# A change to a kernel

A Trainium2 kernel in Tile for eight cores. Each change is traced through the code before it is run; then its result is given, and at the end why.

## The inputs

From the reference program:

~~~python
D_MODEL = 1024
BATCH = 1
SEQ = 256
DEPTH = 1
HEAD_DIM = 64
N_DIFF_HEADS = D_MODEL // HEAD_DIM // 2
DIFF_QK_DIM = HEAD_DIM // 2
N_DIL_HEADS = D_MODEL // HEAD_DIM // 2
N_HEADS_TOTAL = N_DIFF_HEADS + N_DIL_HEADS
MIX_WIDTH = N_HEADS_TOTAL * HEAD_DIM
DIL_PATTERNS = ((128, 1), (512, 4), (2048, 16))
Q_BLOCK = 128
N_EXPERTS = 32
TOP_K = 4
D_FF = D_MODEL
SWIGLU_LIMIT = 7.0
SWIGLU_ALPHA = 1.702
MOE_BLOCK = 256
NORM_EPS = 1e-5
DIFF_Q_COLS = N_DIFF_HEADS * 2 * DIFF_QK_DIM
DIFF_K_COLS = N_DIFF_HEADS * 2 * DIFF_QK_DIM
DIFF_V_COLS = N_DIFF_HEADS * HEAD_DIM
DIL_Q_COLS = N_DIL_HEADS * HEAD_DIM
DIL_K_COLS = N_DIL_HEADS * HEAD_DIM
DIL_V_COLS = N_DIL_HEADS * HEAD_DIM
IN_COLS = DIFF_Q_COLS + DIFF_K_COLS + DIFF_V_COLS + DIL_Q_COLS + DIL_K_COLS + DIL_V_COLS
kernel_name = "hybrid_diffattn_dilated_moe_block"
_drawn_inputs = setup_float32
def setup_float32(seed: int = 0) -> dict:
    key = jax.random.key(0)
    ks = jax.random.split(key, 18)
    f32 = jnp.float32
    nrm = lambda k, shape, scale: jax.random.normal(k, shape, f32) * scale
    return {
        "x": nrm(ks[0], (BATCH, SEQ, D_MODEL), 1.0),
        "attn_norm_w": 1.0 + nrm(ks[1], (DEPTH, D_MODEL), 0.02),
        "w_in": nrm(ks[2], (DEPTH, D_MODEL, IN_COLS), D_MODEL ** -0.5),
        "diff_lambda_q1": nrm(ks[3], (DEPTH, DIFF_QK_DIM), 0.1),
        "diff_lambda_k1": nrm(ks[4], (DEPTH, DIFF_QK_DIM), 0.1),
        "diff_lambda_q2": nrm(ks[5], (DEPTH, DIFF_QK_DIM), 0.1),
        "diff_lambda_k2": nrm(ks[6], (DEPTH, DIFF_QK_DIM), 0.1),
        "diff_subln_w": 1.0 + nrm(ks[7], (DEPTH, HEAD_DIM), 0.02),
        "w_out": nrm(ks[8], (DEPTH, MIX_WIDTH, D_MODEL), MIX_WIDTH ** -0.5),
        "ffn_norm_w": 1.0 + nrm(ks[9], (DEPTH, D_MODEL), 0.02),
        "router_w": nrm(ks[10], (DEPTH, D_MODEL, N_EXPERTS), D_MODEL ** -0.5),
        "router_b": nrm(ks[11], (DEPTH, N_EXPERTS), 0.01),
        "w_gate_up": nrm(ks[12], (DEPTH, N_EXPERTS, D_MODEL, 2 * D_FF), D_MODEL ** -0.5),
        "b_gate_up": nrm(ks[13], (DEPTH, N_EXPERTS, 2 * D_FF), 0.01),
        "w_down": nrm(ks[14], (DEPTH, N_EXPERTS, D_FF, D_MODEL), D_FF ** -0.5),
        "b_down": nrm(ks[15], (DEPTH, N_EXPERTS, D_MODEL), 0.01),
        "final_norm_w": 1.0 + nrm(ks[16], (D_MODEL,), 0.02),
    }
def setup_float32(seed=0):
    import zlib
    import numpy as np
    out = dict(_drawn_inputs(seed))
    spreads = {}
    factors = {'b_gate_up': 8.0, 'b_down': 8.0, 'final_norm_w': 2.858}
    for name, (base, spread) in spreads.items():
        noise = np.random.default_rng([zlib.crc32(name.encode()), seed]).standard_normal(out[name].shape)
        drawn = base * np.exp(spread * noise) if base else spread * noise
        out[name] = __import__('jax').numpy.asarray(drawn.astype(out[name].dtype))
    for name, factor in factors.items():
        out[name] = (out[name] * factor).astype(out[name].dtype)
    return out
def setup_inputs():
    return {k: jnp.asarray(v).astype(jnp.bfloat16) for k, v in setup_float32(0).items()}
~~~

## The kernel

This version passes the check below.

~~~python
import math
import ml_dtypes
import numpy as np
import concourse.bass as bass
import concourse.tile as tile
from concourse import mybir
F32 = mybir.dt.float32
BF16 = mybir.dt.bfloat16
F16 = mybir.dt.float16
ACT = mybir.ActivationFunctionType
ALU = mybir.AluOpType
AX = mybir.AxisListType
ENG = mybir.EngineType
FB_ENG = (ENG.PE, ENG.DVE, ENG.Activation, ENG.Pool, ENG.SP)
SYNC_DEP = mybir.DependencyInfo(mybir.DependencyClass.Sync, mybir.DependencyReason.DATA)
CORES = ("core_a", "core_b", "hbm")
D = 1024
T = 256
NE_LOC = 4
SLOTS = 64
XTRA = T - SLOTS
NBUF = 15
PIECES = ((0, 512), (512, 768), (768, 1024))
LATE = 6
OWN = ((0, 64), (512, 32), (768, 32))
EPS = 1e-5
LIMIT = 7.0
ALPHA = 1.702
NEG = -1e30
LAM_INIT = 0.8 - 0.6 * math.exp(0.0)
def input_shard_spec():
    return {
        "w_out": (None, None, CORES),
        "router_w": (None, CORES, None),
        "w_gate_up": (None, CORES, None, None),
        "b_gate_up": (None, CORES, None),
        "w_down": (None, CORES, None, None),
        "b_down": (None, CORES, None),
    }
def _tables():
    q = np.arange(128)[:, None]
    slopes = 2.0 ** (-8.0 * np.arange(1, 17) / 16)
    bias = np.zeros((8, 128, 512), np.float32)
    d = q + 128 - np.arange(256)[None, :]
    ok = d >= 0
    m = (ok & (d <= 128)).astype(np.float64) + (ok & (d % 4 == 0)) + (ok & (d % 16 == 0))
    lnm = np.log(np.maximum(m, 1))
    for c in range(8):
        bias[c, :, 0:256] = np.where(ok, -slopes[2 * c] * d, NEG)
        bias[c, :, 256:512] = np.where(m > 0, -slopes[2 * c + 1] * d + lnm, NEG)
    tri = (np.arange(128)[:, None] < np.arange(128)[None, :]).astype(np.float32)
    iota = np.broadcast_to(np.arange(2 * SLOTS) % SLOTS - 256.0, (128, 2 * SLOTS))
    cb = np.concatenate([np.eye(128), tri, iota], axis=1).astype(ml_dtypes.bfloat16)
    cb2 = np.broadcast_to(np.arange(SLOTS, T) - 256.0, (128, XTRA)).astype(ml_dtypes.bfloat16)
    return cb, bias, cb2
def kernel(tc, ins, outs):
    nc = tc.nc
    out = outs[0]
    cb_np, bias_np, cb2_np = _tables()
    cb_d = nc.inline_tensor(cb_np, name="c_bf")
    cb2_d = nc.inline_tensor(np.ascontiguousarray(cb2_np), name="c_slots")
    bias_d = nc.inline_tensor(bias_np, name="c_bias")
    ms = tc.manual_schedule(engines={ENG.PE, ENG.DVE, ENG.Activation, ENG.Pool})
    ms.__enter__()
    pid_sp = nc.sync.partition_id()
    pid_pool = nc.gpsimd.partition_id()
    pid_dve = nc.vector.partition_id()
    from contextlib import ExitStack
    with ExitStack() as st:
        P = st.enter_context(tc.sbuf_pool(name="persist", bufs=1))
        W = st.enter_context(tc.sbuf_pool(name="weights", bufs=NBUF))
        mixall = P.tile([128, 8, 256], F16, name="mixall")
        lgall = P.tile([128, 8, 66], F32, name="lgall")
        x2all = P.tile([128, 8, 2, 128], BF16, name="x2all")
        recv = [P.tile([128, 8, 2 * w], BF16, name=f"recv{n}") for n, (_, w) in enumerate(OWN)]
        every = [P.tile([128, 8, 2 * w], BF16, name=f"every{n}") for n, (_, w) in enumerate(OWN[:2])]
        every.append(P.tile([128, 8, 38], F32, name="every2"))
        cc = st.enter_context(tc.collective(
            replica_groups=[list(range(8))],
            shared_outs=[mixall[:], lgall[:], x2all[:], *(t[:] for t in recv), *(t[:] for t in every)],
            sems=9,
        ))
        cb = P.tile([128, 256 + 2 * SLOTS], BF16, name="cb")
        ones = P.tile([128, 256], BF16, name="ones")
        half = P.tile([128, 2], F32, name="half")
        vec = P.tile([32, 128], BF16, name="vec")
        vecT = P.tile([128, 32], F32, name="vecT")
        bias = P.tile([128, 512], F32, name="bias")
        rw = P.tile([128, 32], BF16, name="rw")
        rb = P.tile([128, 32], BF16, name="rb")
        fnw = P.tile([128, 128], BF16, name="fnw")
        bgu = P.tile([128, 2048], BF16, name="bgu")
        bd = P.tile([128, 1024], BF16, name="bd")
        zeros = P.tile([128, 128], BF16, name="zeros")
        ident8 = P.tile([128, 128], BF16, name="ident8")
        epst = P.tile([128, 1], F32, name="epst")
        ident = cb[:, 0:128]
        tri = cb[:, 128:256]
        iota = cb[:, 256:256 + 2 * SLOTS]
        def rsqrt_mean(dst, tmp, ssum, n):
            nc.vector.tensor_scalar(tmp, ssum, 1.0 / n, EPS, ALU.mult, ALU.add)
            nc.gpsimd.tensor_tensor(dst, tmp, half[:, 0:dst.shape[1]], ALU.pow)
        with tc.sbuf_pool(name="phase_a", bufs=1) as A, tc.psum_pool(name="psum_a", bufs=8) as PA:
            x = [A.tile([128, D], BF16, name=f"x{i}") for i in range(2)]
            wi = A.tile([128, 8, 6, 64], BF16, name="wi")
            wo = A.tile([128, 8, 128], BF16, name="wo")
            onesf = A.tile([32, 128], F32, name="onesf")
            identh = A.tile([128, 128], F16, name="identh")
            colscale = A.tile([128, 1], F32, name="colscale")
            xsrc = ins["x"][0].rearrange("(i p) d -> i p d", p=128)
            nc.vector.memset(vec[:], 1.0)
            nc.sync.dma_start(out=x[0][:], in_=xsrc[0])
            nc.scalar.dma_start(out=x[1][:], in_=xsrc[1])
            nc.scalar.dma_start(out=cb[:], in_=cb_d[:, :])
            nc.scalar.dma_start(out=vec[0:8, :], in_=ins["attn_norm_w"][0].rearrange("(k p) -> k p", p=128))
            nc.scalar.dma_start(out=vec[8:16, :], in_=ins["ffn_norm_w"][0].rearrange("(k p) -> k p", p=128))
            wsrc = ins["w_in"][0].rearrange("(k p) (s e) -> p k s e", p=128, s=6)
            wdma = []
            for n, s in ((2, 1), (3, 4), (0, 0), (1, 3), (4, 2), (5, 5)):
                wdma.append(nc.sync.dma_start(out=wi[:, :, n, :], in_=wsrc[:, :, s, bass.ds(pid_sp * 64, 64)]))
            nc.gpsimd.dma_start(out=vec[16:17, 0:64], in_=ins["diff_subln_w"][:, :])
            for n, nm in enumerate(("q1", "k1", "q2", "k2")):
                nc.gpsimd.dma_start(out=vec[18 + n:19 + n, 0:32], in_=ins[f"diff_lambda_{nm}"][:, :])
            nc.gpsimd.dma_start(out=vec[17:18, :], in_=ins["ffn_norm_w"][:, bass.ds(pid_pool * 128, 128)])
            dmas = [wdma[0], wdma[1], wdma[3]]
            def load_chunk(src, kk, nm, pieces):
                t = W.tile([128, 4096], BF16, name=nm, tag="w")
                v = t[:].rearrange("p (k n) -> p k n", k=kk)
                for (a, b) in pieces:
                    d = nc.sync.dma_start(out=v[:, a:b], in_=src[:, a:b])
                    tc.add_manual_dep(d.ins, dmas[-3].ins.name, SYNC_DEP, reason="stream pacing")
                    dmas.append(d)
                return v
            wg, wd = {}, {}
            def load_gate_up(j):
                gsrc = ins["w_gate_up"][0, j].rearrange("(c k p) n -> c p k n", p=128, k=2)
                wg[j] = [load_chunk(gsrc[c], 2, f"wg{j}_{c}", ((0, 1), (1, 2))) for c in range(4)]
            def load_down(j):
                src = ins["w_down"][0, j].rearrange("(k p) n -> p k n", p=128)
                if j < NE_LOC - 1:
                    wd[j] = [load_chunk(src[:, 4 * c:4 * c + 4], 4, f"wd{j}_{c}", ((0, 2), (2, 4))) for c in range(2)]
                else:
                    t = W.tile([128, 4096], BF16, name=f"wd{j}_p1", tag="w")
                    t2 = W.tile([128, 4096], BF16, name=f"wd{j}_p23", tag="w")
                    v = [t[:], t2[:, 0:2048], t2[:, 2048:4096]]
                    wd[j] = []
                    for n, (a, b) in enumerate(PIECES):
                        vv = v[n].rearrange("p (k n) -> p k n", k=8)
                        wd[j].append(vv)
                        for ka, kb in (((0, 4), (4, 8)) if n < 2 else ((0, LATE), (LATE, 8))):
                            d = nc.sync.dma_start(out=vv[:, ka:kb, :], in_=src[:, ka:kb, a:b])
                            tc.add_manual_dep(d.ins, dmas[-3].ins.name, SYNC_DEP, reason="stream pacing")
                            dmas.append(d)
            for j in range(NE_LOC):
                load_gate_up(j)
                if j == NE_LOC - 1:
                    load_down(j - 1)
                if j != NE_LOC - 2:
                    load_down(j)
            nc.vector.memset(onesf[:], 1.0)
            nc.vector.memset(ones[:], 1.0)
            nc.vector.memset(half[:], -0.5)
            nc.vector.memset(colscale[:], 1.0)
            ssq = A.tile([128, 2], F32, name="ssq")
            mx = A.tile([128, 2], F32, name="mx")
            rx = A.tile([128, 2], F32, name="rx")
            sqs = [A.tile([128, D], BF16, name=f"sqs{i}") for i in range(2)]
            nc.vector.scalar_tensor_tensor(sqs[0][:], x[0][:], 1.0, x[0][:], ALU.mult, ALU.mult, accum_out=ssq[:, 0:1])
            nc.scalar.activation(sqs[1][:], x[1][:], ACT.Square, accum_out=ssq[:, 1:2])
            nc.vector.tensor_copy(identh[:], ident)
            nc.vector.tensor_scalar(ident8[:], ident, 0.125, None, ALU.mult)
            nc.vector.memset(epst[:], EPS)
            nc.vector.memset(zeros[:], 0.0)
            rsqrt_mean(rx[:], mx[:], ssq[:], D)
            nc.gpsimd.dma_start(out=bias[:], in_=bias_d[bass.ds(pid_pool, 1), :, :].rearrange("o p f -> p (o f)"))
            xs = A.tile([128, 2, 128], BF16, name="xs")
            xn = [A.tile([128, D], F16, name=f"xn{i}") for i in range(2)]
            xT = A.tile([128, 8, 256], F16, name="xT")
            for i in range(2):
                nc.vector.tensor_scalar(xn[i][:], x[i][:], rx[:, i:i + 1], None, ALU.mult)
                nc.gpsimd.tensor_copy(xs[:, i, :], x[i][:, bass.ds(pid_pool * 128, 128)])
            nc.gpsimd.dma_start(out=wo[0:64, :, :], in_=ins["w_out"][0, 0:512, :].rearrange("(h r) n -> r h n", h=8))
            nc.gpsimd.dma_start(out=wo[64:128, :, :], in_=ins["w_out"][0, 512:1024, :].rearrange("(h r) n -> r h n", h=8))
            nc.gpsimd.dma_start(out=rw[:], in_=ins["router_w"][0])
            nc.gpsimd.dma_start(out=rb[:], in_=ins["router_b"][0].partition_broadcast(128))
            pv = PA.tile([128, 32], BF16, name="pv", tag="ps")
            px = [PA.tile([128, 8, 128], F16, name=f"px{i}", tag="ps") for i in range(2)]
            for i in range(2):
                for k in range(8):
                    nc.tensor.transpose(px[i][:, k, :], xn[i][:, 128 * k:128 * k + 128], identh[:])
                if i == 0:
                    nc.tensor.transpose(pv[:], vec[:], ident[0:32, 0:32])
                    nc.vector.tensor_copy(vecT[:], pv[:])
            for i in range(2):
                nc.vector.tensor_mul(xT[:, 0:5, 128 * i:128 * i + 128], px[i][:, 0:5, :], vecT[:, 0:5].unsqueeze(2).to_broadcast([128, 5, 128]))
                for k in range(5, 8):
                    nc.scalar.activation(xT[:, k, 128 * i:128 * i + 128], px[i][:, k, :], ACT.Copy, scale=vecT[:, k:k + 1])
            lam = A.tile([128, 2], F32, name="lam")
            lprod = A.tile([32, 2], F32, name="lprod")
            neglam = A.tile([128, 1], F32, name="neglam")
            lrow = vecT[0:32, 18:22].rearrange("p (a b) -> p a b", b=2)
            plam = PA.tile([128, 2], F32, name="plam", tag="ps")
            nc.vector.tensor_mul(lprod[:], lrow[:, :, 0], lrow[:, :, 1])
            nc.vector.tensor_scalar(colscale[0:64, :], vecT[0:64, 16:17], 1.0 - LAM_INIT, None, ALU.mult)
            pq = PA.tile([128, 256], F32, name="pq", tag="ps")
            pk = PA.tile([128, 256], F32, name="pk", tag="ps")
            qT = A.tile([128, 256], F16, name="qT")
            kT = A.tile([128, 256], F16, name="kT")
            for (dst, s) in ((pk, 2), (pq, 0)):
                for k in range(8):
                    nc.tensor.matmul(dst[:], lhsT=wi[:, k, s:s + 2, :].rearrange("p a b -> p (a b)"), rhs=xT[:, k, :], start=(k == 0), stop=(k == 7))
            nc.tensor.matmul(plam[:], lhsT=onesf[:], rhs=lprod[:], start=True, stop=True)
            nc.vector.tensor_copy(kT[:], pk[:])
            nc.scalar.activation(lam[:], plam[:], ACT.Exp)
            nc.vector.tensor_copy(qT[:, 128:256], pq[:, 128:256])
            nc.scalar.copy(qT[:, 0:128], pq[:, 0:128])
            mixT = A.tile([128, 256], F16, name="mixT")
            mixT_ps = PA.tile([128, 256], F16, name="mixT_ps", tag="ps")
            tt, ee, ss, pds, pTs, mixs = [], [], [], [], [], []
            for i in range(2):
                nk = 128 * (i + 1)
                tt.append(A.tile([128, 3, nk], F32, name=f"t{i}"))
                ee.append(A.tile([128, 3, nk], F16, name=f"e{i}"))
                ss.append(A.tile([128, 16], F32, name=f"stat{i}"))
                pds.append(A.tile([128, nk], F16, name=f"pd{i}"))
                pTs.append(A.tile([128, 2, nk], F16, name=f"pT{i}"))
                mixs.append(A.tile([128, 2, 64], F16, name=f"mix{i}"))
            boff = {0: 128, 1: 0}
            V = A.tile([128, 2, 128], F16, name="V")
            for i in (1, 0):
                nk = 128 * (i + 1)
                t = tt[i]
                psd = [PA.tile([128, nk], F32, name=f"sd{i}{m}", tag="ps") for m in range(2)]
                psl = PA.tile([128, nk], F32, name=f"sl{i}", tag="ps")
                for m in range(2):
                    nc.tensor.matmul(psd[m][:], lhsT=qT[32 * m:32 * m + 32, 128 * i:128 * i + 128], rhs=kT[32 * m:32 * m + 32, 0:nk], start=True, stop=True)
                nc.tensor.matmul(psl[:], lhsT=qT[64:128, 128 * i:128 * i + 128], rhs=kT[64:128, 0:nk], start=True, stop=True)
                for m in range(2):
                    nc.vector.scalar_tensor_tensor(t[:, m, :], psd[m][:], 32 ** -0.5, bias[:, boff[i]:256], ALU.mult, ALU.add)
                nc.vector.scalar_tensor_tensor(t[:, 2, :], psl[:], 0.125, bias[:, 256 + boff[i]:512], ALU.mult, ALU.add)
                nc.vector.tensor_reduce(out=ss[i][:, 0:3], in_=t[:], op=ALU.max, axis=AX.X, negate=True)
            for i in range(2):
                pvv = PA.tile([128, 128], F32, name=f"pvv{i}", tag="ps")
                for k in range(8):
                    nc.tensor.matmul(pvv[:], lhsT=xT[:, k, 128 * i:128 * i + 128], rhs=wi[:, k, 4:6, :].rearrange("p a b -> p (a b)"), start=(k == 0), stop=(k == 7))
                nc.vector.tensor_copy(V[:, i, :], pvv[:])
            nc.vector.scalar_tensor_tensor(neglam[:], lam[:, 1:2], -LAM_INIT, lam[:, 0:1], ALU.add, ALU.subtract)
            for i in (1, 0):
                for m in range(3):
                    nc.scalar.activation(ee[i][:, m, :], tt[i][:, m, :], ACT.Exp, bias=ss[i][:, m:m + 1], accum_out=ss[i][:, 3 + m:4 + m])
            for i in (1, 0):
                e, stat = ee[i], ss[i]
                nc.vector.reciprocal(stat[:, 6:7], stat[:, 4:5])
                nc.vector.tensor_scalar(stat[:, 8:9], stat[:, 6:7], stat[:, 3:4], neglam[:], ALU.mult, ALU.mult)
                nc.vector.scalar_tensor_tensor(pds[i][:], e[:, 1, :], stat[:, 8:9], e[:, 0, :], ALU.mult, ALU.add)
                nc.vector.tensor_scalar(stat[:, 9:10], stat[:, 3:4], stat[:, 3:4], EPS, ALU.mult, ALU.mult)
                nc.vector.reciprocal(stat[:, 7:8], stat[:, 5:6])
            Us = []
            for i in (1, 0):
                nk = 128 * (i + 1)
                pT = pTs[i]
                pps = [PA.tile([128, nk], F16, name=f"pp{i}{g}", tag="ps") for g in range(2)]
                U = PA.tile([128, 2, 64], F32, name=f"U{i}", tag="ps")
                Us.append(U)
                for g, s in ((0, pds[i][:]), (1, ee[i][:, 2, :])):
                    for b in range(i + 1):
                        nc.tensor.transpose(pps[g][:, 128 * b:128 * b + 128], s[:, 128 * b:128 * b + 128], identh[:])
                nc.vector.tensor_copy(pT[:, 0, :], pps[0][:])
                nc.scalar.copy(pT[:, 1, :], pps[1][:])
                for g in (0, 1):
                    for b in range(i + 1):
                        nc.tensor.matmul(U[:, g, :], lhsT=pT[:, g, 128 * b:128 * b + 128], rhs=V[:, b, 64 * g:64 * g + 64], start=(b == 0), stop=(b == i))
            for i in (1, 0):
                U, stat, mix = Us[1 - i], ss[i], mixs[i]
                scr = A.tile([128, 64], F32, name=f"scr{i}")
                nc.scalar.activation(scr[:], U[:, 0, :], ACT.Square, accum_out=stat[:, 10:11])
                nc.vector.scalar_tensor_tensor(stat[:, 11:12], stat[:, 10:11], 1.0 / 64, stat[:, 9:10], ALU.mult, ALU.add)
                nc.gpsimd.tensor_tensor(stat[:, 12:13], stat[:, 11:12], half[:, 0:1], ALU.pow)
                nc.scalar.activation(mix[:, 1, :], U[:, 1, :], ACT.Copy, scale=stat[:, 7:8])
            for i in (1, 0):
                U, stat, mix = Us[1 - i], ss[i], mixs[i]
                nc.vector.tensor_scalar(mix[:, 0, :], U[:, 0, :], stat[:, 12:13], None, ALU.mult)
                nc.tensor.transpose(mixT_ps[:, 128 * i:128 * i + 128], mix[:].rearrange("p g d -> p (g d)"), identh[:])
            nc.vector.tensor_scalar(mixT[:], mixT_ps[:], colscale[:], None, ALU.mult)
            rwf = A.tile([128, 32], F32, name="rwf")
            nc.vector.tensor_scalar(rwf[:], rw[:], vecT[:, 17:18], None, ALU.mult)
            inc = cc.remote_dma_broadcast_einops(mixall[:], mixT[:], remote_sem=cc.sems[0], repeat="R p f -> S p R f")
            cc.wait_inc(cc.sems[0], inc, acquire=[mixall[:]])
            nc.gpsimd.dma_start(out=bgu[0:128:32, :], in_=ins["b_gate_up"][0])
            nc.gpsimd.dma_start(out=bd[0:128:32, :], in_=ins["b_down"][0])
            fo = 0
            for base, w in OWN:
                nc.gpsimd.dma_start(out=fnw[:, fo:fo + w], in_=ins["final_norm_w"][bass.ds(pid_pool * w + base, w)].partition_broadcast(128))
                fo += w
            po = PA.tile([128, 256], F32, name="po", tag="ps")
            for k in range(8):
                nc.tensor.matmul(po[:], lhsT=wo[:, k, :], rhs=mixall[:, k, :], start=(k == 0), stop=False)
            for i in range(2):
                nc.tensor.matmul(po[:, 128 * i:128 * i + 128], lhsT=xs[:, i, :], rhs=ident, start=False, stop=(i == 1))
            x2T = A.tile([128, 256], F32, name="x2T")
            nc.vector.tensor_copy(x2T[:, 0:128], po[:, 0:128])
            nc.scalar.copy(x2T[:, 128:256], po[:, 128:256])
            x2b = A.tile([128, 2, 128], BF16, name="x2b")
            lgp = A.tile([128, 2, 33], F32, name="lgp")
            pts = []
            for i in range(2):
                pt = PA.tile([128, 128], F32, name=f"pt{i}", tag="ps")
                pts.append(pt)
                for k in range(8):
                    nc.tensor.matmul(pt[:], lhsT=mixall[:, k, 128 * i:128 * i + 128], rhs=wo[:, k, :], start=(k == 0), stop=False)
                nc.tensor.matmul(pt[:], lhsT=ident, rhs=xs[:, i, :], start=False, stop=True)
            pl = PA.tile([128, 2, 32], F32, name="pl", tag="ps")
            for i in range(2):
                nc.tensor.matmul(pl[:, i, :], lhsT=x2T[:, 128 * i:128 * i + 128], rhs=rwf[:], start=True, stop=True)
            for i in range(2):
                scr2 = A.tile([128, 128], BF16, name=f"scr2{i}")
                nc.scalar.activation(scr2[:], pts[i][:], ACT.Square, accum_out=lgp[:, i, 32:33])
                nc.vector.tensor_copy(x2b[:, i, :], pts[i][:])
            nc.vector.tensor_copy(lgp[:, :, 0:32], pl[:])
            inc = cc.remote_dma_broadcast_einops(lgall[:], lgp[:].rearrange("p i n -> p (i n)"), remote_sem=cc.sems[1], repeat="R p f -> S p R f")
            inc2 = cc.remote_dma_broadcast_einops(x2all[:].rearrange("p r i d -> p r (i d)"), x2b[:].rearrange("p i d -> p (i d)"), remote_sem=cc.sems[2], repeat="R p f -> S p R f")
            cc.wait_inc(cc.sems[1], inc, acquire=[lgall[:]])
        M = st.enter_context(tc.sbuf_pool(name="moe", bufs=1))
        PY = st.enter_context(tc.psum_pool(name="psum_y", bufs=1))
        PM = st.enter_context(tc.psum_pool(name="psum_m", bufs=3))
        lg = M.tile([128, 66], F32, name="lg")
        nc.vector.tensor_reduce(out=lg[:], in_=lgall[:].rearrange("p r f -> p f r"), op=ALU.add, axis=AX.X)
        lg3 = lg[:].rearrange("p (i n) -> p i n", i=2)
        r2 = M.tile([128, 2], F32, name="r2")
        mr = M.tile([128, 2], F32, name="mr")
        rsqrt_mean(r2[:], mr[:], lg3[:, :, 32], D)
        logit = M.tile([128, 2, 32], F32, name="logit")
        m8 = M.tile([128, 2, 8], F32, name="m8")
        negm = M.tile([128, 2], F32, name="negm")
        ex = M.tile([128, 2, 32], F32, name="ex")
        ge = M.tile([128, 2, 32], F32, name="ge")
        gs = M.tile([128, 2], F32, name="gs")
        rgs = M.tile([128, 2], F32, name="rgs")
        for i in range(2):
            nc.vector.scalar_tensor_tensor(logit[:, i, :], lg3[:, i, 0:32], r2[:, i:i + 1], rb[:], ALU.mult, ALU.add)
            nc.vector.max(out=m8[:, i, :], in_=logit[:, i, :])
        ml = M.tile([128, 2, 4], BF16, name="ml")
        lo = M.tile([128, 2, 4], F32, name="lo")
        nc.vector.tensor_copy(lo[:], logit[:, :, bass.ds(pid_dve * 4, 4)])
        nc.vector.tensor_tensor(ml[:], lo[:], m8[:, :, 3:4].to_broadcast([128, 2, 4]), ALU.is_ge)
        pp = PM.tile([128, 2, 4], F32, name="ppos", tag="ps")
        nc.tensor.matmul(pp[:, 0, :], lhsT=tri, rhs=ml[:, 0, :], start=True, stop=True)
        nc.tensor.matmul(pp[:, 1, :], lhsT=ones[:, 0:128], rhs=ml[:, 0, :], start=True, stop=False)
        nc.tensor.matmul(pp[:, 1, :], lhsT=tri, rhs=ml[:, 1, :], start=False, stop=True)
        cnt = PM.tile([128, 4], F32, name="cnt", tag="ps")
        nc.tensor.matmul(cnt[:], lhsT=ones[:, 0:128], rhs=ml[:, 0, :], start=True, stop=False)
        nc.tensor.matmul(cnt[:], lhsT=ones[:, 0:128], rhs=ml[:, 1, :], start=False, stop=True)
        nc.vector.tensor_scalar(negm[:], m8[:, :, 0], -1.0, None, ALU.mult)
        posm = M.tile([128, 2, 4], F32, name="posm")
        nc.vector.scalar_tensor_tensor(posm[:], ml[:], -256.0, pp[:], ALU.mult, ALU.add)
        selr = M.tile([128, 2, 4 * SLOTS], BF16, name="selr")
        selg = M.tile([128, 2, 4, 2 * SLOTS], BF16, name="selg")
        for i in range(2):
            for j in range(4):
                nc.vector.tensor_scalar(selr[:, i, SLOTS * j:SLOTS * j + SLOTS], iota[:, 0:SLOTS], posm[:, i, j:j + 1], r2[:, i:i + 1], ALU.is_equal, ALU.mult)
        for i in range(2):
            nc.scalar.activation(ex[:, i, :], logit[:, i, :], ACT.Exp, bias=negm[:, i:i + 1])
        for i in range(2):
            nc.vector.scalar_tensor_tensor(ge[:, i, :], logit[:, i, :], m8[:, i, 3:4], ex[:, i, :], ALU.is_ge, ALU.mult, accum_out=gs[:, i:i + 1])
        nc.vector.reciprocal(rgs[:], gs[:])
        gl = M.tile([128, 2, 4], F32, name="gl")
        nc.vector.tensor_tensor(gl[:], ge[:, :, bass.ds(pid_dve * 4, 4)], rgs[:].unsqueeze(2).to_broadcast([128, 2, 4]), ALU.mult)
        cmax = M.tile([128, 1], F32, name="cmax")
        cint = M.tile([128, 5], mybir.dt.int32, name="cint")
        nc.vector.tensor_reduce(out=cmax[:], in_=cnt[:], op=ALU.max, axis=AX.X)
        nc.vector.tensor_copy(cint[:, 0:1], cmax[:])
        nc.vector.tensor_copy(cint[:, 1:5], cnt[:])
        cc.wait_inc(cc.sems[2], inc2, acquire=[x2all[:]])
        xg = M.tile([128, 8, 4 * SLOTS], BF16, name="xg")
        for k in range(8):
            pg = PM.tile([128, 4 * SLOTS], F32, name=f"pg{k}", tag="ps")
            for i in range(2):
                nc.tensor.matmul(pg[:], lhsT=x2all[:, k, i, :], rhs=selr[:, i, :], start=(i == 0), stop=(i == 1))
            if k % 2 == 0:
                nc.vector.tensor_scalar(xg[:, k, :], pg[:], vecT[:, 8 + k:9 + k], None, ALU.mult)
            else:
                nc.scalar.activation(xg[:, k, :], pg[:], ACT.Copy, scale=vecT[:, 8 + k:9 + k])
        yA = [PY.tile([128, 512], F32, name=f"yA{i}") for i in range(2)]
        yC = PY.tile([128, 2, 256], F32, name="yC")
        yD = [PY.tile([128, 512], F32, name=f"yD{i}") for i in range(2)]
        ydst = lambda i: ((yA[i][:], 0, 0), (yC[:, i, :], 1, 0), (yD[i][:, 0:256], 1, 256))
        for i in range(2):
            for dst, a, b, s in ((yA[i][:], 0, 4, True), (yC[:, i, :], 4, 6, i == 0), (yD[i][:, 0:256], 6, 8, True)):
                nc.tensor.matmul(dst, lhsT=ident8[:], rhs=x2all[:, a:b, i, :], start=s, stop=False, skip_group_check=True)
        for j in range(4):
            for i in range(2):
                nc.vector.tensor_scalar(selg[:, i, j, :], iota, posm[:, i, j:j + 1], gl[:, i, j:j + 1], ALU.is_equal, ALU.mult)
        ppt = PM.tile([2 * SLOTS, 4, 256], BF16, name="ppt", tag="ps")
        for j in range(4):
            for i in range(2):
                nc.tensor.transpose(ppt[:, j, 128 * i:128 * i + 128], selg[:, i, j, :], ident)
        PT = M.tile([2 * SLOTS, 4, 256], BF16, name="PT")
        nc.vector.tensor_copy(PT[:, 0:2], ppt[:, 0:2])
        nc.scalar.copy(PT[:, 2:4], ppt[:, 2:4])
        yb = [M.tile([128, 8, 2, w], BF16, name=f"yb{n}") for n, (_, w) in enumerate(OWN)]
        fl = lambda t: t[:].rearrange("p f s -> p (f s)")
        acts = {}
        def keep_clock(n):
            for _ in range(n):
                nc.tensor.matmul(yD[0][:, 256:512], lhsT=zeros[:], rhs=x2all[:, 0, :, :], start=False, stop=False, skip_group_check=True)
        def gate_up_bias(j):
            b0 = 32 * j
            pgu = [PM.tile([128, 8, SLOTS], F32, name=f"pgu{j}{h}", tag="ps") for h in range(2)]
            for h in range(2):
                for f in range(8):
                    col = 1024 * h + 128 * f
                    nc.tensor.matmul(pgu[h][:, f, :], lhsT=bgu[b0:b0 + 1, col:col + 128], rhs=ones[b0:b0 + 1, 0:SLOTS], start=(f == 0), stop=False, skip_group_check=True)
            return pgu
        def gate_up(j, fill=0, pgu=None):
            pgu = pgu or gate_up_bias(j)
            for c in range(4):
                for h in range(2):
                    for f in range(8):
                        col = 1024 * h + 128 * f
                        for k in (2 * c, 2 * c + 1):
                            nc.tensor.matmul(pgu[h][:, f, :], lhsT=wg[j][c][:, k % 2, col:col + 128], rhs=xg[:, k, SLOTS * j:SLOTS * j + SLOTS], start=False, stop=(k == 7), skip_group_check=True)
                keep_clock(fill)
            g = M.tile([128, 8 * SLOTS], F32, name=f"g{j}", tag="g")
            u = M.tile([128, 8 * SLOTS], F32, name=f"u{j}", tag="u")
            sg = M.tile([128, 8 * SLOTS], F32, name=f"sg{j}", tag="sg")
            act = acts[j] = M.tile([128, 8, SLOTS], BF16, name=f"act{j}")
            nc.vector.tensor_scalar(g[:], fl(pgu[0]), LIMIT, None, ALU.min)
            nc.scalar.activation(sg[:], g[:], ACT.Sigmoid, scale=ALPHA)
            nc.vector.tensor_scalar(u[:], fl(pgu[1]), LIMIT, -LIMIT, ALU.min, ALU.max)
            nc.vector.scalar_tensor_tensor(u[:], u[:], 1.0, g[:], ALU.add, ALU.mult)
            nc.vector.tensor_mul(fl(act), u[:], sg[:])
            if j == NE_LOC - 1:
                acts["sg"] = sg
        def down(j, fill=0):
            b0 = 32 * j
            dn = M.tile([2 * SLOTS, 512], BF16, name=f"dn{j}", tag="dn")
            pdn = PM.tile([2 * SLOTS, 512], F32, name=f"pdn{j}", tag="ps")
            for h in range(2):
                nc.tensor.matmul(pdn[64 * h:64 * h + 64, :], lhsT=ones[b0:b0 + 1, 0:SLOTS], rhs=bd[b0:b0 + 1, 512 * h:512 * h + 512], start=True, stop=False, skip_group_check=True)
            for f in range(8):
                for h in range(2):
                    nc.tensor.matmul(pdn[64 * h:64 * h + 64, :], lhsT=acts[j][:, f, :], rhs=wd[j][f // 4][:, f % 4, 512 * h:512 * h + 512], start=False, stop=(f == 7), skip_group_check=True)
                if f % 2:
                    keep_clock(fill)
            nc.vector.tensor_copy(dn[:], pdn[:])
            def scatter():
                for i in range(2):
                    for dst, h, o in ydst(i):
                        nc.tensor.matmul(dst, lhsT=PT[64 * h:64 * h + 64, j, 128 * i:128 * i + 128], rhs=dn[64 * h:64 * h + 64, o:o + dst.shape[-1]],
                                         start=False, stop=False, skip_group_check=True)
            return scatter
        def overflow():
            io = FB.tile([128, XTRA], BF16, name="io")
            nc.gpsimd.dma_start(out=io[:], in_=cb2_d[:, :])
            groups = ((0, 128), (128, XTRA))
            ov = PM.tile([128, 2, 256], F32, name="ov", tag="ps")
            with tc.For_i(0, NE_LOC) as jv:
                cj = nc.values_load(cint[0:1, bass.ds(jv + 1, 1)], engines=FB_ENG, min_val=0, max_val=T)
                with tc.If(cj > SLOTS, label="expert"):
                    js = bass.ds(jv, 1)
                    sr = FB.tile([128, 2, XTRA], BF16, name="sr")
                    xo = FB.tile([128, 8, XTRA], BF16, name="xo")
                    PO = FB.tile([128, 2, 256], BF16, name="PO")
                    ao = FB.tile([128, 8, XTRA], BF16, name="ao")
                    bgo = FB.tile([1, 2048], BF16, name="bgo")
                    bdo = FB.tile([1, 1024], BF16, name="bdo")
                    pj = FB.tile([128, 2], F32, name="pj")
                    gj = FB.tile([128, 2], F32, name="gj")
                    nc.gpsimd.dma_start(out=bgo[:], in_=ins["b_gate_up"][0, js, :])
                    nc.gpsimd.dma_start(out=bdo[:], in_=ins["b_down"][0, js, :])
                    nc.vector.tensor_copy(pj[:].unsqueeze(2), posm[:, :, js])
                    nc.vector.tensor_copy(gj[:].unsqueeze(2), gl[:, :, js])
                    for i in range(2):
                        nc.vector.tensor_scalar(sr[:, i, :], io[:], pj[:, i:i + 1], r2[:, i:i + 1], ALU.is_equal, ALU.mult)
                    for k in range(8):
                        po_ = ov[:, k % 2, 0:XTRA]
                        for i in range(2):
                            nc.tensor.matmul(po_, lhsT=x2all[:, k, i, :], rhs=sr[:, i, :], start=(i == 0), stop=(i == 1))
                        nc.vector.tensor_scalar(xo[:, k, :], po_, vecT[:, 8 + k:9 + k], None, ALU.mult)
                    sq = sr
                    for i in range(2):
                        nc.vector.tensor_scalar(sq[:, i, :], io[:], pj[:, i:i + 1], gj[:, i:i + 1], ALU.is_equal, ALU.mult)
                    for g_, (a, b) in enumerate(groups):
                        for i in range(2):
                            nc.tensor.matmul(ov[0:b - a, g_, 128 * i:128 * i + 128], lhsT=sq[:, i, a:b], rhs=ident, start=True, stop=True)
                        nc.vector.tensor_copy(PO[0:b - a, g_, :], ov[0:b - a, g_, :])
                    gsrc = ins["w_gate_up"][0, js].rearrange("o (k p) n -> p (o k) n", p=128)
                    with tc.For_i(0, 8) as fv:
                        wt = FB.tile([128, 8, 2, 128], BF16, name="wtg", tag="wt")
                        gu = ov[:, :, 0:XTRA]
                        for h in range(2):
                            nc.gpsimd.dma_start(out=wt[:, :, h, :], in_=gsrc[:, :, bass.ds(fv * 128 + 1024 * h, 128)])
                        for h in range(2):
                            nc.tensor.matmul(gu[:, h, :], lhsT=bgo[:, bass.ds(fv * 128 + 1024 * h, 128)], rhs=ones[0:1, 0:XTRA], start=True, stop=False)
                            for k in range(8):
                                nc.tensor.matmul(gu[:, h, :], lhsT=wt[:, k, h, :], rhs=xo[:, k, :], start=False, stop=(k == 7))
                        g_ = FB.tile([128, XTRA], F32, name="go")
                        u_ = FB.tile([128, XTRA], F32, name="uo")
                        s_ = FB.tile([128, XTRA], F32, name="so")
                        nc.vector.tensor_scalar(g_[:], gu[:, 0, :], LIMIT, None, ALU.min)
                        nc.scalar.activation(s_[:], g_[:], ACT.Sigmoid, scale=ALPHA)
                        nc.vector.tensor_scalar(u_[:], gu[:, 1, :], LIMIT, -LIMIT, ALU.min, ALU.max)
                        nc.vector.scalar_tensor_tensor(u_[:], u_[:], 1.0, g_[:], ALU.add, ALU.mult)
                        nc.vector.tensor_mul(ao[:, bass.ds(fv, 1), :], u_[:].unsqueeze(1), s_[:].unsqueeze(1))
                    dsrc = ins["w_down"][0, js].rearrange("o (k p) c -> p (o k) c", p=128)
                    do = FB.tile([128, 2, 1024], BF16, name="do")
                    with tc.For_i(0, 4) as nv:
                        wt = FB.tile([128, 8, 256], BF16, name="wto", tag="wt")
                        nc.gpsimd.dma_start(out=wt[:], in_=dsrc[:, :, bass.ds(nv * 256, 256)])
                        for g_, (a, b) in enumerate(groups):
                            pd_ = ov[:, g_, :]
                            nc.tensor.matmul(pd_[0:b - a, :], lhsT=ones[0:1, 0:b - a], rhs=bdo[:, bass.ds(nv * 256, 256)], start=True, stop=False)
                            for f in range(8):
                                nc.tensor.matmul(pd_[0:b - a, :], lhsT=ao[:, f, a:b], rhs=wt[:, f, :], start=False, stop=(f == 7))
                            nc.vector.tensor_copy(do[0:b - a, g_, bass.ds(nv * 256, 256)], pd_[0:b - a, :])
                    for g_, (a, b) in enumerate(groups):
                        for i in range(2):
                            for dst, c0, c1 in ((yA[i][:], 0, 512), (yC[:, i, :], 512, 768), (yD[i][:, 0:256], 768, 1024)):
                                nc.tensor.matmul(dst, lhsT=PO[0:b - a, g_, 128 * i:128 * i + 128], rhs=do[0:b - a, g_, c0:c1], start=False, stop=False, skip_group_check=True)
        FB = st.enter_context(tc.sbuf_pool(name="overflow", bufs=1))
        gate_up(0)
        gate_up(1)
        sc = down(0)
        gate_up(2, 1)
        sc()
        sc = down(1)
        pgu3 = gate_up_bias(3)
        count = nc.values_load(cint[0:1, 0:1], engines=FB_ENG, min_val=0, max_val=T)
        with tc.If(count > SLOTS, label="overflow"):
            overflow()
        gate_up(3, 2, pgu3)
        sc()
        warm = M.tile([128, 1], F32, name="warm")
        nc.scalar.activation(warm[:], acts["sg"][:, 0:1], ACT.Sqrt)
        sc = down(2, 3)
        last = NE_LOC - 1
        b0 = 32 * last
        dns, pdns = [], []
        for n, (a, b) in enumerate(PIECES):
            dns.append(M.tile([2 * SLOTS, b - a], BF16, name=f"dnp{n}"))
        def piece_bias(n):
            a, b = PIECES[n]
            pdns.append(PM.tile([2 * SLOTS, b - a], F32, name=f"pdnp{n}", tag="ps"))
            nc.tensor.matmul(pdns[n][0:64, :], lhsT=ones[b0:b0 + 1, 0:SLOTS], rhs=bd[b0:b0 + 1, a:b], start=True, stop=False, skip_group_check=True)
        def piece_mm(n, fs):
            for f in fs:
                h = f % 2
                nc.tensor.matmul(pdns[n][64 * h:64 * h + 64, :], lhsT=acts[last][:, f, :], rhs=wd[last][n][:, f, :], start=(f == 1), stop=(f >= 6), skip_group_check=True)
        def piece_scatter(n):
            for i in range(2):
                nc.tensor.matmul(ydst(i)[n][0], lhsT=PT[:, last, 128 * i:128 * i + 128], rhs=dns[n][:], start=False, stop=True, skip_group_check=True)
        def send(n):
            return cc.remote_dma_broadcast_einops(recv[n][:], yb[n][:].rearrange("p s i d -> p s (i d)"), remote_sem=cc.sems[3 + n], rearrange="R p S f -> S p R f")
        psa = PM.tile([SLOTS, 8 - LATE, 128], BF16, name="psa", tag="ps")
        asl = M.tile([SLOTS, 8 - LATE, 128], BF16, name="asl")
        sact = M.tile([128, 8 - LATE, 256], BF16, name="sact")
        for f in range(LATE, 8):
            nc.tensor.transpose(psa[:, f - LATE, :], acts[last][:, f, :], ident)
        nc.vector.tensor_copy(asl[:], psa[:])
        piece_bias(0)
        piece_mm(0, range(4))
        pss = PM.tile([128, 8 - LATE, 256], F32, name="pss", tag="ps")
        for f in range(8 - LATE):
            nc.tensor.matmul(pss[:, f, :], lhsT=asl[:, f, :], rhs=PT[0:SLOTS, last, :], start=True, stop=True)
        nc.scalar.copy(sact[:], pss[:])
        keep_clock(2)
        sc()
        piece_mm(0, range(4, 8))
        nc.scalar.copy(dns[0][:], pdns[0][:])
        piece_bias(1)
        piece_bias(2)
        piece_mm(1, range(8))
        piece_scatter(0)
        nc.vector.tensor_copy(dns[1][:], pdns[1][:])
        nc.vector.tensor_copy(yb[0][:, :, 0, :], yA[0][:].rearrange("p (s d) -> p s d", d=64))
        nc.scalar.copy(yb[0][:, :, 1, :], yA[1][:].rearrange("p (s d) -> p s d", d=64))
        incs = [send(0)]
        piece_scatter(1)
        keep_clock(1)
        nc.scalar.copy(yb[1][:].rearrange("p s i d -> p i s d"), yC[:].rearrange("p i (s d) -> p i s d", d=32))
        incs.append(send(1))
        piece_mm(2, range(LATE))
        nc.vector.tensor_copy(dns[2][:], pdns[2][:])
        for i in range(2):
            for f in range(LATE, 8):
                nc.tensor.matmul(yD[i][:, 0:256], lhsT=sact[:, f - LATE, 128 * i:128 * i + 128], rhs=wd[last][2][:, f, :], start=False, stop=False, skip_group_check=True)
        piece_scatter(2)
        nc.vector.tensor_copy(yb[2][:, :, 0, :], yD[0][:, 0:256].rearrange("p (s d) -> p s d", d=32))
        nc.scalar.copy(yb[2][:, :, 1, :], yD[1][:, 0:256].rearrange("p (s d) -> p s d", d=32))
        incs.append(send(2))
        keep_clock(2)
        msg = [M.tile([128, 2, w], BF16, name=f"msg{n}") for n, (_, w) in enumerate(OWN[:2])]
        msgB = M.tile([128, 38], F32, name="msgB")
        pf = [PM.tile([128, 2, w], F32, name=f"pf{n}", tag="ps") for n, (_, w) in enumerate(OWN)]
        scr = [M.tile([128, 2, w], BF16, name=f"scrf{n}") for n, (_, w) in enumerate(OWN)]
        def total(n):
            cc.wait_inc(cc.sems[3 + n], incs[n], acquire=[recv[n][:]])
            for r in range(8):
                nc.tensor.matmul(pf[n][:].rearrange("p i d -> p (i d)"), lhsT=ident, rhs=recv[n][:, r, :], start=(r == 0), stop=(r == 7))
        fo = 0
        for n in range(2):
            w = OWN[n][1]
            total(n)
            nc.vector.tensor_mul(msg[n][:], pf[n][:], fnw[:, fo:fo + w].unsqueeze(1).to_broadcast([128, 2, w]))
            incs.append(cc.remote_dma_broadcast_einops(every[n][:], msg[n][:].rearrange("p i d -> p (i d)"), remote_sem=cc.sems[6 + n], repeat="R p f -> S p R f"))
            for i in range(2):
                nc.scalar.activation(scr[n][:, i, :], pf[n][:, i, :], ACT.Square, accum_out=msgB[:, 32 + 2 * n + i:33 + 2 * n + i])
            fo += w
        total(2)
        xB = M.tile([128, 2, 32], F32, name="xB")
        nc.vector.tensor_copy(xB[:], pf[2][:])
        nc.scalar.activation(scr[2][:, 0, :], xB[:, 0, :], ACT.Square, accum_out=msgB[:, 36:37])
        nc.vector.scalar_tensor_tensor(scr[2][:, 1, :], xB[:, 1, :], 1.0, xB[:, 1, :], ALU.mult, ALU.mult, accum_out=msgB[:, 37:38])
        nc.vector.tensor_mul(msgB[:, 0:32].bitcast(BF16).rearrange("p (i d) -> p i d", i=2), xB[:], fnw[:, 96:128].unsqueeze(1).to_broadcast([128, 2, 32]))
        incs.append(cc.remote_dma_broadcast_einops(every[2][:], msgB[:], remote_sem=cc.sems[8], repeat="R p f -> S p R f"))
        for n in range(3):
            cc.wait_inc(cc.sems[6 + n], incs[3 + n], acquire=[every[n][:]])
        tot = M.tile([128, 2], F32, name="tot")
        mt = M.tile([128, 2], F32, name="mt")
        rt = M.tile([128, 2], F32, name="rt")
        nc.vector.tensor_reduce(out=tot[:], in_=every[2][:, :, 32:38].rearrange("p r (a i) -> p i r a", i=2), op=ALU.add, axis=AX.XY)
        nc.scalar.activation(mt[:], tot[:], ACT.Sqrt, bias=epst[:], scale=1.0 / D)
        nc.vector.reciprocal(rt[:], mt[:])
        odst = out[0].rearrange("(i p) d -> i p d", p=128)
        osb = M.tile([128, 2, D], BF16, name="osb")
        def scaled(n, i):
            (a, b), w = PIECES[n], OWN[n][1]
            src = every[n][:, :, w * i:w * i + w] if n < 2 else every[2][:, :, 16 * i:16 * i + 16].bitcast(BF16)
            dst = osb[:, i, a:b].rearrange("p (r d) -> p r d", r=8)
            if n < 2:
                nc.vector.tensor_scalar(dst, src, rt[:, i:i + 1], None, ALU.mult)
            else:
                nc.scalar.activation(dst, src, ACT.Copy, scale=rt[:, i:i + 1])
        for i in range(2):
            scaled(0, i)
            scaled(2, i)
            nc.sync.dma_start(out=odst[i][:, 0:512], in_=osb[:, i, 0:512])
        for i in range(2):
            scaled(1, i)
        nc.scalar.dma_start(out=out[0].rearrange("(i p) d -> p i d", p=128)[:, :, 512:1024], in_=osb[:, :, 512:1024])
        ms.__exit__(None, None, None)
~~~

## The check

Each version is built for the chip and then run in the instruction-level simulator with its race detector on. The run must end, and the outputs must be finite and agree with the reference within bounds. A version can fail by a data race, a semaphore race, a deadlock, NaN or inf, wrong values, a read of memory that it has not written, or a refusal by the build. The simulator fills memory that was never written with NaN and refuses most reads of bytes that still belong to an earlier tile. Tile gives a tile its slot at its first write; tiles of one tag take their slots in the order in which the code first writes them, while other ready work may be reordered; a deadlock over slots is found when the kernel is built.

## Change 1, to the kernel above

~~~diff
--- before.py
+++ after.py
@@ -38,28 +38,21 @@
         "b_down": (None, CORES, None),
     }
 def _tables():
-    q = np.arange(128)[:, None]
-    slopes = 2.0 ** (-8.0 * np.arange(1, 17) / 16)
-    bias = np.zeros((8, 128, 512), np.float32)
-    d = q + 128 - np.arange(256)[None, :]
+    d = np.arange(128)[:, None] + 128 - np.arange(256)[None, :]
     ok = d >= 0
     m = (ok & (d <= 128)).astype(np.float64) + (ok & (d % 4 == 0)) + (ok & (d % 16 == 0))
-    lnm = np.log(np.maximum(m, 1))
-    for c in range(8):
-        bias[c, :, 0:256] = np.where(ok, -slopes[2 * c] * d, NEG)
-        bias[c, :, 256:512] = np.where(m > 0, -slopes[2 * c + 1] * d + lnm, NEG)
-    tri = (np.arange(128)[:, None] < np.arange(128)[None, :]).astype(np.float32)
-    iota = np.broadcast_to(np.arange(2 * SLOTS) % SLOTS - 256.0, (128, 2 * SLOTS))
-    cb = np.concatenate([np.eye(128), tri, iota], axis=1).astype(ml_dtypes.bfloat16)
+    lnm = np.where(m > 0, np.log(np.maximum(m, 1)), -3e4).astype(np.float16)
+    slopes = -(2.0 ** (-8.0 * np.arange(1, 17) / 16)).reshape(8, 1, 2)
+    slopes = np.ascontiguousarray(np.broadcast_to(slopes, (8, 128, 2)).astype(np.float32))
     cb2 = np.broadcast_to(np.arange(SLOTS, T) - 256.0, (128, XTRA)).astype(ml_dtypes.bfloat16)
-    return cb, bias, cb2
+    return lnm, slopes, np.ascontiguousarray(cb2)
 def kernel(tc, ins, outs):
     nc = tc.nc
     out = outs[0]
-    cb_np, bias_np, cb2_np = _tables()
-    cb_d = nc.inline_tensor(cb_np, name="c_bf")
-    cb2_d = nc.inline_tensor(np.ascontiguousarray(cb2_np), name="c_slots")
-    bias_d = nc.inline_tensor(bias_np, name="c_bias")
+    lnm_np, slopes_np, cb2_np = _tables()
+    lnm_d = nc.inline_tensor(lnm_np, name="c_lnm")
+    slopes_d = nc.inline_tensor(slopes_np, name="c_slopes")
+    cb2_d = nc.inline_tensor(cb2_np, name="c_slots")
     ms = tc.manual_schedule(engines={ENG.PE, ENG.DVE, ENG.Activation, ENG.Pool})
     ms.__enter__()
     pid_sp = nc.sync.partition_id()
@@ -68,6 +61,13 @@
     from contextlib import ExitStack
     with ExitStack() as st:
         P = st.enter_context(tc.sbuf_pool(name="persist", bufs=1))
+        cb = P.tile([128, 256 + 2 * SLOTS], BF16, name="cb")
+        dist = P.tile([128, 256], F32, name="dist")
+        ident = cb[:, 0:128]
+        tri = cb[:, 128:256]
+        iota = cb[:, 256:256 + 2 * SLOTS]
+        nc.gpsimd.iota(dist[:], pattern=[[-1, 256]], base=128, channel_multiplier=1, allow_small_or_imprecise_dtypes=True)
+        nc.gpsimd.iota(iota, pattern=[[0, 2], [1, SLOTS]], base=-256, channel_multiplier=0, allow_small_or_imprecise_dtypes=True)
         W = st.enter_context(tc.sbuf_pool(name="weights", bufs=NBUF))
         mixall = P.tile([128, 8, 256], F16, name="mixall")
         lgall = P.tile([128, 8, 66], F32, name="lgall")
@@ -80,12 +80,10 @@
             shared_outs=[mixall[:], lgall[:], x2all[:], *(t[:] for t in recv), *(t[:] for t in every)],
             sems=9,
         ))
-        cb = P.tile([128, 256 + 2 * SLOTS], BF16, name="cb")
         ones = P.tile([128, 256], BF16, name="ones")
         half = P.tile([128, 2], F32, name="half")
         vec = P.tile([32, 128], BF16, name="vec")
         vecT = P.tile([128, 32], F32, name="vecT")
-        bias = P.tile([128, 512], F32, name="bias")
         rw = P.tile([128, 32], BF16, name="rw")
         rb = P.tile([128, 32], BF16, name="rb")
         fnw = P.tile([128, 128], BF16, name="fnw")
@@ -94,9 +92,6 @@
         zeros = P.tile([128, 128], BF16, name="zeros")
         ident8 = P.tile([128, 128], BF16, name="ident8")
         epst = P.tile([128, 1], F32, name="epst")
-        ident = cb[:, 0:128]
-        tri = cb[:, 128:256]
-        iota = cb[:, 256:256 + 2 * SLOTS]
         def rsqrt_mean(dst, tmp, ssum, n):
             nc.vector.tensor_scalar(tmp, ssum, 1.0 / n, EPS, ALU.mult, ALU.add)
             nc.gpsimd.tensor_tensor(dst, tmp, half[:, 0:dst.shape[1]], ALU.pow)
@@ -107,11 +102,14 @@
             onesf = A.tile([32, 128], F32, name="onesf")
             identh = A.tile([128, 128], F16, name="identh")
             colscale = A.tile([128, 1], F32, name="colscale")
+            bias = A.tile([128, 512], F32, name="bias")
+            lnm = A.tile([128, 256], F16, name="lnm")
+            slopes = A.tile([128, 2], F32, name="slopes")
             xsrc = ins["x"][0].rearrange("(i p) d -> i p d", p=128)
             nc.vector.memset(vec[:], 1.0)
             nc.sync.dma_start(out=x[0][:], in_=xsrc[0])
             nc.scalar.dma_start(out=x[1][:], in_=xsrc[1])
-            nc.scalar.dma_start(out=cb[:], in_=cb_d[:, :])
+            nc.scalar.dma_start(out=lnm[:], in_=lnm_d[:, :])
             nc.scalar.dma_start(out=vec[0:8, :], in_=ins["attn_norm_w"][0].rearrange("(k p) -> k p", p=128))
             nc.scalar.dma_start(out=vec[8:16, :], in_=ins["ffn_norm_w"][0].rearrange("(k p) -> k p", p=128))
             wsrc = ins["w_in"][0].rearrange("(k p) (s e) -> p k s e", p=128, s=6)
@@ -121,6 +119,7 @@
             nc.gpsimd.dma_start(out=vec[16:17, 0:64], in_=ins["diff_subln_w"][:, :])
             for n, nm in enumerate(("q1", "k1", "q2", "k2")):
                 nc.gpsimd.dma_start(out=vec[18 + n:19 + n, 0:32], in_=ins[f"diff_lambda_{nm}"][:, :])
+            nc.gpsimd.dma_start(out=slopes[:], in_=slopes_d[bass.ds(pid_pool, 1), :, :].rearrange("o p f -> p (o f)"))
             nc.gpsimd.dma_start(out=vec[17:18, :], in_=ins["ffn_norm_w"][:, bass.ds(pid_pool * 128, 128)])
             dmas = [wdma[0], wdma[1], wdma[3]]
             def load_chunk(src, kk, nm, pieces):
@@ -161,6 +160,8 @@
             nc.vector.memset(ones[:], 1.0)
             nc.vector.memset(half[:], -0.5)
             nc.vector.memset(colscale[:], 1.0)
+            nc.vector.tensor_scalar(ident, dist[:, 128:256], 0.0, None, ALU.is_equal)
+            nc.vector.tensor_scalar(tri, dist[:, 128:256], 0.0, None, ALU.is_lt)
             ssq = A.tile([128, 2], F32, name="ssq")
             mx = A.tile([128, 2], F32, name="mx")
             rx = A.tile([128, 2], F32, name="rx")
@@ -172,7 +173,10 @@
             nc.vector.memset(epst[:], EPS)
             nc.vector.memset(zeros[:], 0.0)
             rsqrt_mean(rx[:], mx[:], ssq[:], D)
-            nc.gpsimd.dma_start(out=bias[:], in_=bias_d[bass.ds(pid_pool, 1), :, :].rearrange("o p f -> p (o f)"))
+            nc.vector.tensor_scalar(bias[:, 0:256], dist[:], 0.0, NEG, ALU.is_lt, ALU.mult)
+            nc.vector.scalar_tensor_tensor(bias[:, 0:256], dist[:], slopes[:, 0:1], bias[:, 0:256], ALU.mult, ALU.add)
+            nc.vector.scalar_tensor_tensor(bias[:, 256:512], lnm[:], 1e26, lnm[:], ALU.mult, ALU.min)
+            nc.vector.scalar_tensor_tensor(bias[:, 256:512], dist[:], slopes[:, 1:2], bias[:, 256:512], ALU.mult, ALU.add)
             xs = A.tile([128, 2, 128], BF16, name="xs")
             xn = [A.tile([128, D], F16, name=f"xn{i}") for i in range(2)]
             xT = A.tile([128, 8, 256], F16, name="xT")
@@ -588,7 +592,6 @@
         nc.vector.tensor_copy(yb[2][:, :, 0, :], yD[0][:, 0:256].rearrange("p (s d) -> p s d", d=32))
         nc.scalar.copy(yb[2][:, :, 1, :], yD[1][:, 0:256].rearrange("p (s d) -> p s d", d=32))
         incs.append(send(2))
-        keep_clock(2)
         msg = [M.tile([128, 2, w], BF16, name=f"msg{n}") for n, (_, w) in enumerate(OWN[:2])]
         msgB = M.tile([128, 38], F32, name="msgB")
         pf = [PM.tile([128, 2, w], F32, name=f"pf{n}", tag="ps") for n, (_, w) in enumerate(OWN)]
~~~

### Trace

1. Hunks in order.
- `_tables`: drops the host-built `cb` and `bias`; returns `lnm` f16 [128,256], `slopes` f32 [8,128,2] and `cb2`.
- Inline tensors: `c_lnm` and `c_slopes` replace `c_bf` and `c_bias`; `c_slots` stays.
- Pool head: `cb` moves to the front of `P`, `dist` [128,256] F32 is new, and two `nc.gpsimd.iota` calls run before `W` and `cc` open.
- `bias` leaves `P`, and the slice names move up.
- Phase A: `bias`, `lnm`, `slopes` are allocated in `A`; the ACT-queue load of `cb` becomes `lnm`; a Pool-queue load of `slopes` is added.
- DVE: `ident` and `tri` are computed from `dist`; four instructions build `bias` after `rsqrt_mean`.
- Tail: `keep_clock(2)` after `send(2)` is removed (PE, bank of `yD[0]`).

2. `dist`: `pattern=[[-1, 256]], base=128, channel_multiplier=1` gives 128 + p - j. At p=0: 128 at j=0, 0 at j=128, -127 at j=255. At p=127: 255 down to 0. This equals the removed `d = q + 128 - np.arange(256)`. All values are small integers, exact in F32.

3. `iota`: `pattern=[[0, 2], [1, SLOTS]], base=-256, channel_multiplier=0` gives -256..-193 twice, the old `np.arange(2 * SLOTS) % SLOTS - 256.0`. BF16 holds every integer of magnitude up to 256, so `is_equal` against `posm` matches as before. The output slice is [128,128] and the pattern counts 2 x 64 = 128 elements. Does the builder want the pattern dims to match the output dims? The counts agree; the Trainium skill does not say more, and nothing printed shows a refusal. Some residual risk stays here.

4. `ident` and `tri`: `dist[:, 128:256]` is p - j' with j' in 0..127. `is_equal` 0.0 is the identity; `is_lt` 0.0 is 1 where p < j', the old `tri`. Both are single-source DVE operations from SBUF F32 to SBUF BF16, which are legal.

5. Writers before readers for `cb`: columns 256:384 come from Pool, 0:256 from DVE. The first reader of `ident` is `nc.vector.tensor_copy(identh[:], ident)`, later on DVE than `nc.vector.tensor_scalar(ident, ...)`. `ident8`, the `pv` transpose and the `po`/`pt` matmuls come later still. `tri` and `iota` are first read in the MoE phase. The three column ranges are disjoint and fill all 384, so no column is left as NaN. The Pool-to-DVE edge on `dist` is an ordinary tile dependency for which Tile emits the wait; the DVE-to-DVE read of `ident` gets one too.

6. First half of `bias`: `(dist < 0) * NEG` is -1e30 or a zero (possibly -0). Then `dist * slopes[:, 0:1] + bias`. The host `slopes` is -(2^(-8n/16)) reshaped to (8,1,2), so core c holds heads 2c and 2c+1, as in the old `slopes[2 * c]` and `slopes[2 * c + 1]`. For d < 0 the product is at most 127 and vanishes against -1e30. Values match the old table. The output equals `in1` address for address in the second instruction, so each element is read before its own write. `scalar_tensor_tensor` has two tensor sources; the 2x_2P split that breaks shifted overlaps needs a single source, and there is no shift here.

7. Second half: does `lnm * 1e26` overflow? `lnm` holds 0, 0.693, 1.0986 or -3e4, with -3e4 inside f16 range. The Trainium skill's Vector engine page says compute is FP32 internally, so the products are 0, about 7e25, about 1.1e26 and -3e30, all finite in fp32. `min` with `lnm` returns `lnm` for the nonnegative values and -3e30 for the masked ones. Adding `dist * slopes[:, 1:2]` then gives -slope*d + ln m. For masked d < 0 the sum stays near -3e30. The immediate 1e26 is an fp32 immediate, not an f16 one, so it is not inf.

8. Effect on softmax: every query row has d = 0 unmasked (m = 3), so the maximum is finite; `exp` of about -3e30 is 0, as with -1e30. The f16 rounding of ln 2 and ln 3 is a few 1e-4, which shifts attention weights by well under bf16 noise. For i=0 the slice `bias[:, 128:256]` is d = p - j', unchanged. Wrong values do not follow.

9. Operand legality: `slopes[:, 0:1]` is a [P,1] F32 scalar in SBUF; inputs `dist` (F32) and `lnm` (f16) are in SBUF starting at partition 0; the output is SBUF F32. Both inputs start in the same quadrant, so the different-quadrant hang does not arise.

10. Loads: `slopes_d[bass.ds(pid_pool, 1), :, :]` rearranged to [128,2] fits `slopes[128,2]`, with no cast. `lnm_d` [128,256] f16 to F16 has no cast, as the ACT queue requires. `pid_pool` is read before the pools open. Both loads stand before the DVE instructions that consume them.

11. Could the fixed engine orders close a cycle? Pool: iotas, vec loads (which need DVE's `vec` memset), `slopes`, `vec[17]`, then `pow` (which needs DVE's `mx`). DVE: memsets, `ident`/`tri` (need the iotas, first on Pool), `ssq`, `mx`, then bias (needs `slopes` and `lnm`, both issued without needing any later DVE work), then `xn` (needs `rx` from `pow`). ACT issues `lnm` before `Square`. Every edge points to earlier work, so the queues drain.

12. Early Pool writes before `tc.collective`: `cb` and `dist` are not in `shared_outs`; no remote core writes them. Other `P` tiles were always created after `W` opened, so opening order is no new constraint. All cores run one program, so shared addresses stay equal. The body of `tc.collective` is not printed.

13. Space: `P` changes by +1024 - 2048 = -1024 bytes per partition. `A` grows by 2048 + 512 + 32 = 2592 bytes. `A` sums to roughly 41 KB before, about 43 KB now. It closes before `M`, and `M` (about 34 KB) plus `FB` (about 25 KB) occupy more than that later. The peak therefore lies in the second phase, and it shrinks. `bias`, `lnm` and `slopes` have no reader after `A` closes: their last reads are the bias instructions and the score `scalar_tensor_tensor`.

14. Removed `keep_clock(2)`: it added zeros into `yD[0][:, 256:512]`, columns no printed line reads. Did it carry a needed wait? The next PE work is `total(0)`, with its own `cc.wait_inc(cc.sems[3], ...)` and `pf` tiles in `PM`, whose slot releases Tile tracks. The copy of `yD[0]` into `yb[2]` depends on `piece_scatter(2)`, not on the filler. Removing it drops one same-bank access and orders nothing else. `zeros` still has other users.

15. Weighing: no certain fault emerged. The riskiest new access is the two-dim `iota` pattern into a flat BF16 slice, closed by equal element counts and `allow_small_or_imprecise_dtypes=True`. Next is the 1e26 scaling, closed by fp32 arithmetic. The forecast is that the version should pass.

Verdict before the run: it passes the check (chance of passing: 85 in 100).

### Result

The version passed the check.

## Why change 1 passed

A near version produced NaN or inf:

~~~text
concourse.bass_interp.WorkerFailure: Worker process crashed during simulation: 1 (exit code 1), 2 (exit code 1), 3 (exit code 1), 4 (exit code 1), 5 (exit code 1), 6 (exit code 1), 7 (exit code 1), 8 (exit code 1)
Worker 1 raised bass_rust.NonfiniteError: c_lnm has 14272 nonfinite elements, 43.5546875%
(The other workers' errors are in this exception's `raised`, and on stderr.)
~~~

From that version to this one:

~~~diff
--- before.py
+++ after.py
@@ -42,5 +42,5 @@
     ok = d >= 0
     m = (ok & (d <= 128)).astype(np.float64) + (ok & (d % 4 == 0)) + (ok & (d % 16 == 0))
-    lnm = np.where(m > 0, np.log(np.maximum(m, 1)), -np.inf).astype(np.float16)
+    lnm = np.where(m > 0, np.log(np.maximum(m, 1)), -3e4).astype(np.float16)
     slopes = -(2.0 ** (-8.0 * np.arange(1, 17) / 16)).reshape(8, 1, 2)
     slopes = np.ascontiguousarray(np.broadcast_to(slopes, (8, 128, 2)).astype(np.float32))
@@ -176,5 +176,6 @@
             nc.vector.tensor_scalar(bias[:, 0:256], dist[:], 0.0, NEG, ALU.is_lt, ALU.mult)
             nc.vector.scalar_tensor_tensor(bias[:, 0:256], dist[:], slopes[:, 0:1], bias[:, 0:256], ALU.mult, ALU.add)
-            nc.vector.scalar_tensor_tensor(bias[:, 256:512], dist[:], slopes[:, 1:2], lnm[:], ALU.mult, ALU.add)
+            nc.vector.scalar_tensor_tensor(bias[:, 256:512], lnm[:], 1e26, lnm[:], ALU.mult, ALU.min)
+            nc.vector.scalar_tensor_tensor(bias[:, 256:512], dist[:], slopes[:, 1:2], bias[:, 256:512], ALU.mult, ALU.add)
             xs = A.tile([128, 2, 128], BF16, name="xs")
             xn = [A.tile([128, D], F16, name=f"xn{i}") for i in range(2)]
~~~

The delicate place is the mask of the dilated head, which now travels as the f16 table `c_lnm`. The near version filled masked entries with `-np.inf`, and its run stopped on the input table itself: "c_lnm has 14272 nonfinite elements".

The count fits the mask. Future keys (`d < 0`) give 128·127/2 = 8128 entries. Of the 8128 with `d > 128`, 1984 are multiples of 4, leaving 6144 masked. 8128 + 6144 = 14272, and 14272/32768 is the printed 43.5546875%.

The line `-3e4).astype(np.float16)` removes all of them, since -30000 is finite in f16; `NEG` would not be. `lnm[:], 1e26, lnm[:], ALU.mult, ALU.min` then rebuilds a huge mask: 0, ln 2 and ln 3 scale to non-negative values, so the minimum keeps the table value, while masked entries become -3e30. The Trainium skill's Vector engine page gives FP32 compute, where these stay finite. Each query keeps its `d = 0` key, so the row maximum is finite and masked weights vanish.

The deciding rule, that the simulation refuses this nonfinite inline table, comes from the message. On a chip -inf would likely have been harmless, because the ScalarE page gives exp(−Inf) = 0; not run.

The trace in hindsight. The forecast was right. Step 7 decided it: it asked whether the f16 table and its scaled products stay finite, which is where the near version broke. It spelled out only "masked d < 0"; the 6144 masked entries with `d > 128` go the same way.

False: step 14, "drops one same-bank access"; `keep_clock(2)` runs its loop twice, so two matmuls go. The conclusion stands.

The pass settles step 3's doubt about the two-dim `iota` pattern, and step 12's early Pool writes before `tc.collective`, whose body is not printed, as far as the build and simulator go.

To carry over. When a mask is moved into a narrower host table, check that every stored entry is finite in that dtype, then follow the masked and unmasked values separately through the arithmetic that restores the mask.
